# A change to a kernel

A Trainium2 kernel in raw Bass. Each change is traced through the code before it is run; then its result is given, and at the end why.

## The inputs

From the reference program:

~~~python
D_MODEL = 1024
BATCH = 1
SEQ = 512
DEPTH = 2
GRID_W = 64
CTX_LEN = 256
N_MIXERS = 4
RMS_EPS = 1e-6
D_FF = 4 * D_MODEL
GA_HEAD_DIM = 128
GA_N_HEADS = D_MODEL // GA_HEAD_DIM
GA_N_KV = 2
GA_GROUP = GA_N_HEADS // GA_N_KV
ROPE_THETA = 10000.0
Q_BLOCK = 128
HY_ORDER = 2
HY_SHORT = 3
HY_FILTER_HIDDEN = 64
HY_BANDS = 16
HY_EMB = 1 + 2 * HY_BANDS
HY_DECAY_SHORT = 0.3
HY_DECAY_LONG = 1.5
HY_TARGET = 1e-2
SSM_D_INNER = 2 * D_MODEL
SSM_HEAD_DIM = 64
SSM_N_HEADS = SSM_D_INNER // SSM_HEAD_DIM
SSM_GROUPS = 4
SSM_D_STATE = 128
SSM_CONV = 3
SSM_CHUNK = 128
SSM_GN = SSM_GROUPS * SSM_D_STATE
SSM_IN_DIM = 2 * SSM_D_INNER + 2 * SSM_GN + 2 * SSM_N_HEADS
NA_HEAD_DIM = 64
NA_N_HEADS = D_MODEL // NA_HEAD_DIM
NA_KH = 8
NA_KW = 16
kernel_name = 'hybrid_dit_interleaved_prefix_ctx'
~~~

The reference program's inputs, by name, type and shape:

~~~text
x: float32 [1, 512, 1024]
c: float32 [1, 1024]
ctx: float32 [1, 256, 1024]
c_ctx: float32 [1024]
ada_w: float32 [2, 1024, 6144]
ada_b: float32 [2, 6144]
norm_g: float32 [2, 4, 1024]
mlp_w1: float32 [2, 1024, 4096]
mlp_w2: float32 [2, 4096, 1024]
ga_w_in: float32 [1, 1024, 1536]
ga_q_gain: float32 [1, 128]
ga_k_gain: float32 [1, 128]
ga_w_out: float32 [1, 1024, 1024]
hy_w_in: float32 [1, 1024, 3072]
hy_conv_w: float32 [1, 3, 3072]
hy_conv_b: float32 [1, 3072]
hy_f_w1: float32 [1, 33, 64]
hy_f_b1: float32 [1, 64]
hy_f_w2: float32 [1, 64, 64]
hy_f_b2: float32 [1, 64]
hy_f_w3: float32 [1, 64, 4096]
hy_f_freq: float32 [1, 2, 64]
hy_skip: float32 [1, 2, 1024]
hy_w_out: float32 [1, 1024, 1024]
ssm_w_in: float32 [0, 1024, 5184]
ssm_conv_w: float32 [0, 3, 3072]
ssm_conv_b: float32 [0, 3072]
ssm_dt_bias: float32 [0, 2, 32]
ssm_a_log: float32 [0, 2, 32]
ssm_d: float32 [0, 32]
ssm_norm_g: float32 [0, 2048]
ssm_w_out: float32 [0, 2048, 1024]
na_w_in: float32 [0, 1024, 3072]
na_rpb: float32 [0, 16, 15, 31]
na_w_out: float32 [0, 1024, 1024]
~~~

## The kernel

This version passes the check below. Parts that the changes do not touch are left out, as marked.

~~~python
import math
from contextlib import ExitStack
import concourse.bass as bass
import concourse.mybir as mybir
import numpy as np
F32 = mybir.dt.float32
F32R = mybir.dt.float32r
ALU = mybir.AluOpType
ACT = mybir.ActivationFunctionType
AX = mybir.AxisListType
P = 128
D = 1024
KC = D // P
NT = 512
NC = 256
NK = NT + NC
KT = NK // P
HD = 128
NH = 8
NKV = 2
GROUP = NH // NKV
QT = NT // P
EPS = 1e-6
FH = 64
NFEAT = 33
GRID_W = 64
QUARTERS = 4
QKV_ORDER = (0, 1, 2, 3, 8, 9, 4, 5, 6, 7, 10, 11)
QKV_UNITS = len(QKV_ORDER)
UNIT_Q = [QKV_ORDER.index(h) for h in range(NH)]
UNIT_K = [QKV_ORDER.index(NH + g) for g in range(NKV)]
UNIT_V = [QKV_ORDER.index(NH + NKV + g) for g in range(NKV)]
OUT_UNITS = 8
MLP_UNITS = QUARTERS * 16
HY_UNITS = 24
U_QKV = 0
U_OUT0 = U_QKV + QKV_UNITS
U_MLP0 = U_OUT0 + OUT_UNITS
U_HY = U_MLP0 + MLP_UNITS
U_OUT1 = U_HY + HY_UNITS
U_MLP1 = U_OUT1 + OUT_UNITS
UNITS = U_MLP1 + MLP_UNITS
AHEAD = 3
ADA_START = [0, 16, 40]
ADA_RING = 4
ADA_HEAD = 8
ADA_OUT = 24
ADA_ATT = 8
ADA_QUARTER = 16
ADA_ROWS = 80
C_G, C_AB, C_QG, C_KG = 0, 64, 160, 161
C_CW, C_CB, C_SK, C_F = 162, 234, 258, 274
NCOLS = 280
CE, CO, SE, SO, CEI, SEI = range(6)
TWO_PI_A = 6.28125
TWO_PI_B = float(np.float32(2 * math.pi - 6.28125))
TWO_PI_C = float(np.float32(2 * math.pi - 6.28125 - TWO_PI_B))
MAGIC = 12582912.0
def build(nc, xT, ctxT, cT, cols, wpack, ahead, apack, fw1, fw2, fw3, featsT, decay, tables, consts, ropes, fdram, out):
    with ExitStack() as ctx:
        def sb(name, shape, dt=F32, stack=ctx):
            return stack.enter_context(nc.sbuf_tensor(name, shape, dt))
        def sem(name):
            return ctx.enter_context(nc.semaphore(name))
        raw = sb("raw", [P, 2, D])
        with ExitStack() as area:
            ablk = sb("ablk", [P, ADA_RING, 4, NT], F32, area)
        whi = sb("whi", [P, 4, D], F32R)
        wlo = sb("wlo", [P, 4, D], F32R)
        araw = sb("araw", [P, 2, D])
        x = sb("x", [P, KC, NT])
        hhi = sb("hhi", [P, KC, NT], F32R)
        hlo = sb("hlo", [P, KC, NT], F32R)
        ghi = sb("ghi", [P, KC, NT], F32R)
        glo = sb("glo", [P, KC, NT], F32R)
        S = sb("scratch", [P, 12, NT])
        cst = sb("consts", [P, 3, P])
        col = sb("cols", [P, NCOLS])
        cs = sb("cs", [P, KC, 2])
        ce = sb("ce", [P, KC, 2])
        mods = sb("mods", [P, 96 + 16])
        gain = sb("gain", [P, 2, 4, KC])
        gainc = sb("gainc", [P, KC])
        nmax = sb("nmax", [P, 2])
        rsum = sb("rsum", [P, 2])
        rinv = sb("rinv", [P, 2])
        asum = sb("asum", [P, ADA_QUARTER])
        qg = sb("qg", [P, 1])
        rq = sb("rq", [P, NH * QT])
        bmax = sb("bmax", [P, 2])
        epst = sb("eps", [P, 1])
        tap2 = sb("tap2", [P, 2, NT])
        ident, ones, rotm = (cst[:, n, :] for n in range(3))
        y = S[:, 0:KC, :]
        with ExitStack() as area:
            thi = sb("thi", [P, 6, NT], F32R, area)
            tlo = sb("tlo", [P, 6, NT], F32R, area)
            fs = sb("fs", [P, 12, NT], F32, area)
        with ExitStack() as area:
            khi = sb("khi", [P, NKV, NK], F32R, area)
            klo = sb("klo", [P, NKV, NK], F32R, area)
            vhi = sb("vhi", [P, KT, NKV, HD], F32R, area)
            vlo = sb("vlo", [P, KT, NKV, HD], F32R, area)
            phi = sb("phi", [P, 2, KT, 2 * P], F32R, area)
            plo = sb("plo", [P, 2, KT, 2 * P], F32R, area)
        with ExitStack() as area:
            sb("below", [P, 4 * NKV * NK], F32, area)
            chi = sb("chi", [P, KC, NC], F32R, area)
# ... lines 109 to 123 left out
        AB = ctx.enter_context(nc.psum_tensor("bank01", [P, 2, NT], F32))
        B2 = ctx.enter_context(nc.psum_tensor("bank2", [P, NT], F32))
        B3 = ctx.enter_context(nc.psum_tensor("bank3", [P, NT], F32))
        SC = ctx.enter_context(nc.psum_tensor("bank45", [P, 2, NT], F32))
        SD = ctx.enter_context(nc.psum_tensor("bank67", [P, 2, NT], F32))
        SCD = (SC, SD)
# ... lines 130 to 147 left out
        evac_done = sem("evac_done")
# ... lines 149 to 182 left out
        sd_done = sem("sd_done")
        rs_done = sem("rs_done")
        scaled_done = sem("scaled_done")
        x_done = sem("x_done")
        ht_done = sem("ht_done")
        hhi_done = sem("hhi_done")
        h_done = sem("h_done")
        vt_done = sem("vt_done")
        vhi_done = sem("vhi_done")
        vlo_done = sem("vlo_done")
        rq_done = sem("rq_done")
        job_sq = sem("job_sq")
        job_ss = sem("job_ss")
        job_sd = sem("job_sd")
        job_qn = sem("job_qn")
        job_rot = sem("job_rot")
        job_cos = sem("job_cos")
        job_sin = sem("job_sin")
        job_full = sem("job_full")
        job_hi = sem("job_hi")
        job_lo = sem("job_lo")
        score_done = sem("score_done")
        nmax_done = sem("nmax_done")
        exp_done = sem("exp_done")
        rinv_done = sem("rinv_done")
        p_done = sem("p_done")
        pt_done = sem("pt_done")
        phi_done = sem("phi_done")
        plo_done = sem("plo_done")
        pv_done = sem("pv_done")
        ohi_done = sem("ohi_done")
# ... lines 214 to 240 left out
        FPAIR = ((hhi, hlo), (ghi, glo))
        FE = (fs[:, 8, :], fs[:, 9, :])
        FO = (fs[:, 10, :], S[:, 4, :])
        DEC = (fs[:, 11, :], S[:, 9, :])
        GEN = (AB[:, 0, :], AB[:, 1, :], B2[:, :], B3[:, :])
# ... lines 246 to 255 left out
        ROPE = [n for n, job in enumerate(JOBS) if job[3] is not None]
        KJOBS = [n for n, job in enumerate(JOBS) if job[4]]
        def value_of(n):
            _, _, w, r, key, hi, lo = JOBS[n]
            if not key:
                return S[:, UNIT_Q.index(JOBS[n][0]) % 3, :]
            g = KJOBS.index(n) // 2
            return S[:, 6 + g, :] if r is not None else S[:, 3, g * NC:(g + 1) * NC]
        def root_of(n):
            g = KJOBS.index(n) // 2
            return S[:, 8 + g, :] if JOBS[n][3] is not None else tap2[:, 1, g * NC:(g + 1) * NC]
        def key_of(n):
            return KJOBS.index(n) + 1
        def turned_jobs(t):
            return ([(n, job) for n, job in jobs_of(t - 2) if job[4]]
                    + [(n, job) for n, job in jobs_of(t - 1) if not job[4]])
        SCORE = [b[:, :, :].rearrange("p a b -> p (a b)")[:, 0:NK] for b in SCD]
        TRIO = (AB, SC, SD)
        def spread(a):
            return TRIO[a % 3][:, :, :].rearrange("p a b -> p (a b)")[:, 0:NK]
        def score(n):
            return spread(2 * n + 1)
        def turned(m):
            return spread(2 * (m + 3))
        CSQ = fs[:, 0:4, :].rearrange("p a (b n) -> p (a b) n", b=2)
        CRS = tap2[:, 0, 0:NC]
        CTX_STEPS = {1: range(3), 2: range(3, 6), 3: range(6, KC)}
        XH = [S[:, 4 + j % 4, :] for j in range(KC)]
        YC = [y[:, j, :] for j in range(KC)]
        PROB = [S[:, 2 * n:2 * n + 2, :].rearrange("p a b -> p (a b)")[:, 0:NK] for n in range(2)]
        FP, FP_, FQ, FQ_ = (araw[:, n // 2, n % 2 * NT:(n % 2 + 1) * NT] for n in range(4))
        UNIT_RAW = (es[:, 0, :], tap2[:, 0, :])
        UNIT_TAPS = (es[:, 1, :], tap2[:, 1, :])
        SPEC = (S[:, 10, :], es[:, 2, :], S[:, 11, :], S[:, 8, :])
        XC, XC_, XS, XS_ = (S[:, 8 + n, :] for n in range(4))
        def jobs_of(t):
            return [(n, job) for n, job in enumerate(JOBS) if job[0] == t]
        NQ = NH * QT
        STAGES = [(0, 0), (0, 1), (1, 0), (1, 1)]
        BOUND = [(0, 1, 0, 2, 0, 24), (0, 3, 1, 0, 1, 0), (1, 1, 1, 2, 1, 24), (1, 3, None, None, None, None)]
        NORMS_BEFORE = 2
        FCOL = {n: C_F + n for n in range(4)}
        def f(ap):
            return ap.bitcast(F32)
        aline = araw[0:2, :, :].rearrange("p a b -> p (a b)")
        crow = S[:, 6:8, :].rearrange("p a b -> p (a b)")
        def arow_slot(k, early=False):
            if k < 2:
                return araw[:, k, :]
            if early:
                return S[:, 4 + 2 * k:6 + 2 * k, :].rearrange("p a b -> p (a b)")
            return amore[:, k - 2, :]
        def gcol(l, n, j):
            return gain[:, l, n, j:j + 1]
        def shift(l, t, j, v=0):
            return mods[:, 96 * v + 48 * l + t + j:96 * v + 48 * l + t + j + 1]
        class Own:
            def __init__(self, eng, s):
                self.eng, self.s, self.n = eng, s, 0
            def __call__(self, ins):
                self.wait(self.mark(ins))
            def mark(self, ins):
                self.n += 1
                ins.then_inc(self.s, 1)
                return self.n
            def wait(self, n):
                self.eng.wait_ge(self.s, n)
        def complex_product(own, op, t, c, s, fp, fq):
            m = own.mark(op(t, c, fp, ALU.mult))
            own.wait(m)
            m = own.mark(op(c, c, fq, ALU.mult))
            n = own.mark(op(fp, s, fp, ALU.mult))
            own.wait(m)
            m = own.mark(op(fq, s, fq, ALU.mult))
            own.wait(n)
            last = op(c, c, fp, ALU.add)
            return m, last
        @block.sync
        def _(sp):
            sp.dma_start(cst[:, :, :], consts).then_inc(small_in, 16)
            sp.dma_start(col[:, :], cols).then_inc(small_in, 16)
            sp.dma_start(cs[:, :, :], cT).then_inc(small_in, 16)
# ... lines 338 to 341 left out
            def load_head(b):
                if b >= ADA_RING:
                    sp.wait_ge(ahead_used, b - ADA_RING + 1)
                sp.dma_start(ablk[:, b % ADA_RING, :, :], ahead[b]).then_inc(ahead_in[b % ADA_RING], 16)
# ... lines 346 to 350 left out
            def load_decay(n):
                q, tt = divmod(n, 4)
                if n >= 2:
                    sp.wait_ge(gen_used, 2 * n - 2)
                sp.dma_start(DEC[n % 2], decay[q // 2, tt]).then_inc(decay_in[n % 2], 16)
            def load_unit(u, s):
                sp.wait_ge(hi_done, u - 1)
                sp.wait_ge(lo_done, u - 1)
                sp.dma_start(raw[:, s, :], wpack[u]).then_inc(raw_in[s], 16)
# ... lines 360 to 384 left out
            def load_units(u0, u1):
                if u0 % 2:
                    load_unit(u0, 1)
                    u0 += 1
                with sp.Fori(0, (u1 - u0) // 2) as i:
                    for s in range(2):
                        load_unit(u0 + 2 * i + s, s)
                if u1 % 2:
                    load_unit(u1 - 1, 0)
            load_units(4, U_OUT0 + 5)
            sp.wait_ge(job_lo, len(JOBS))
            def load_row(r, k, used=None, early=False):
                if used is not None:
                    sp.wait_ge(arow_done, used)
                sp.dma_start(arow_slot(k, early), apack[r]).then_inc(arow_in[k], 16)
# ... lines 400 to 410 left out
            def load_quarter(q, rows):
                for s in range(16):
                    load_unit(U_MLP0 + 5 + 16 * q + s, (s + 1) % 2)
                    if s < rows:
                        r = ADA_OUT + ADA_QUARTER * q + s
                        load_row(r + ADA_RING, s % ADA_RING, r + 1)
# ... lines 417 to 426 left out
        def _(pool):
            nc.gpsimd.memset(epst[:, :], EPS).then_inc(eps_set, 1)
            def x_squares(j):
                dst = S[:, 6 + (j == 0), :]
                ins = nc.gpsimd.tensor_tensor(dst, x[:, j, :], x[:, j, :], ALU.mult)
                if j:
                    own(ins)
                    ins = nc.gpsimd.tensor_tensor(S[:, 7, :], S[:, 7, :], S[:, 6, :], ALU.add)
                ins.then_inc(xsq_done, 1)
                pool.wait_ge(xsq_done, j + 1)
            own = Own(pool, own_pool)
            pool.wait_ge(acol_done, 16)
            pool.dma_start(araw[:, :, 0:NT], ropes).then_inc(rope_in, 16)
            pool.wait_ge(x_in, 16)
            pool.wait_ge(fmlp_done, 2)
            for j in range(KC):
                x_squares(j)
            for m in (6, 7):
                pool.wait_ge(fodd_done, 12 + 4 * (m - 5))
                pool.wait_ge(filt_out, 16 * m)
                for n, (a, b, op) in enumerate(((tap2[:, 0, :], S[:, 10, :], ALU.add),
                                                (tap2[:, 0, :], S[:, 10, :], ALU.subtract),
                                                (tap2[:, 1, :], S[:, 11, :], ALU.add),
                                                (S[:, 11, :], tap2[:, 1, :], ALU.subtract))):
                    nc.gpsimd.tensor_tensor(S[:, n, :], a, b, op).then_inc(fout_done, 1)
            def y_squares(b):
                for j in range(KC):
                    if b == 0 and j in (0, 2, 4):
                        third = j // 2
                        if third:
                            pool.wait_ge(tlo_done, third + 1)
                        else:
                            pool.wait_ge(arow_done, ADA_ATT)
                        pool.dma_start(S[:, 8:10, :], tables[:, 2 * third:2 * third + 2, :]).then_inc(table2_in, 16)
                    if b % 2 == 0:
                        pool.wait_ge(evac_done, (U_OUT0, U_OUT1)[b // 2] + j + 1)
                    else:
                        pool.wait_ge(y_done, b // 2 * 32 + 24 + j + 1)
                    dst = S[:, 10 + (j == 0), :]
                    ins = nc.gpsimd.tensor_tensor(dst, y[:, j, :], y[:, j, :], ALU.mult)
                    if 0 < j < KC - 1:
                        own(ins)
                        ins = nc.gpsimd.tensor_tensor(S[:, 11, :], S[:, 11, :], S[:, 10, :], ALU.add)
                    ins.then_inc(ysq_done, 1)
                    pool.wait_ge(ysq_done, b * KC + j + 1)
            def x_pairs(b):
                for i in range(KC // 2):
                    pool.wait_ge(sq_done, b * KC + 2 * i + 2)
                    nc.gpsimd.tensor_tensor(y[:, 2 * i, :], y[:, 2 * i, :], y[:, 2 * i + 1, :],
                                            ALU.add).then_inc(pair_done, 1)
            y_squares(0)
            x_pairs(0)
            pool.wait_ge(h_done, 3 * KC)
            nc.gpsimd.memset(y, 0.0).then_inc(y_zero, 1)
            pool.wait_ge(g_done, 32)
            y_squares(1)
            x_pairs(1)
            pool.wait_ge(arow_done, ADA_ROWS)
            def load_spectrum(m):
                o, c = STAGES[m // 2]
                if m:
                    pool.wait_ge(filt_used, m)
                else:
                    pool.wait_ge(filt_out, 8 * 16)
                pool.dma_start(araw[:, :, :].rearrange("p a (b n) -> p (a b) n", b=2),
                               fdram[2 * (2 * c + o) + m % 2]).then_inc(filt_in, 16)
# ... lines 493 to 495 left out
            x_pairs(2)
            pool.wait_ge(h_done, 5 * KC)
            nc.gpsimd.memset(y, 0.0).then_inc(y_zero, 1)
            pool.wait_ge(g_done, 64)
            y_squares(3)
        @block.scalar
        def _(act):
            own = Own(act, own_act)
            A = nc.scalar.activation
            def prep(u, s, r):
                act.wait_ge(raw_in[r], (u - r) * 8 + 16)
                if not isinstance(u, int) or u >= 4:
                    act.wait_ge(unit_done, u - 3)
                A(whi[:, s, :], raw[:, r, :], ACT.Copy).then_inc(hi_done, 1)
            def operand_hi(k, hi, l, t, v, buf, js):
                for j in js:
                    act.wait_ge(ht_done, k * KC + j + 1)
                    A(hi[:, j, :], buf[j], ACT.Identity, bias=shift(l, t, j, v)).then_inc(hhi_done, 1)
            act.wait_ge(small_in, 96)
            A(ce[:, :, :], cs[:, :, :], ACT.Exp, scale=-1.0).then_inc(silu_e, 1)
# ... lines 516 to 521 left out
            def filter_his(n):
                q, tt = divmod(n, 4)
                hi = FPAIR[q % 2][0]
                if q >= 2:
                    act.wait_ge(fdft_done, 2 * (q - 1))
                if tt == 0:
                    act.wait_ge(row0_done, q + 1)
                else:
                    act.wait_ge(gen_used, 2 * n + 1)
                A(hi[:, tt, :], FE[n % 2], ACT.Copy).then_inc(eo_hi, 1)
                act.wait_ge(gen_used, 2 * n + 2)
                A(hi[:, 4 + tt, :], FO[n % 2], ACT.Copy).then_inc(eo_hi, 1)
            def ada_line(c):
                act.wait_ge(ahead_used, 2 * c + 2)
                A(aline[:, c * NT:(c + 1) * NT], SCD[c // 2][0:2, c % 2, :], ACT.Copy).then_inc(aline_done, 1)
            def filter_odds(m):
                act.wait_ge(fdft_done, m + 1)
                if m:
                    act.wait_ge(fout_done, 4 * m)
                A(S[:, 10, :], SC[:, 1, :], ACT.Copy).then_inc(fodd_done, 1)
                A(S[:, 11, :], SD[:, 1, :], ACT.Copy).then_inc(fodd_done, 1)
                if m >= 6:
                    A(tap2[:, 0, :], SC[:, 0, :], ACT.Copy).then_inc(fodd_done, 1)
                    A(tap2[:, 1, :], SD[:, 0, :], ACT.Copy).then_inc(fodd_done, 1)
# ... lines 546 to 567 left out
            def value_his(t):
                for n, (_, ps, w, r, key, hi, lo) in turned_jobs(t):
                    if r is None:
                        act.wait_ge(job_qn, key_of(n))
                    else:
                        act.wait_ge(job_full, r + 1)
                    A(hi, S[:, 10 + r % 2, :] if r is not None else value_of(n), ACT.Copy).then_inc(job_hi, 1)
# ... lines 575 to 649 left out
            def out_units(u0):
                for j in range(OUT_UNITS):
                    u = u0 + j
                    prep(u + AHEAD, (j + AHEAD) % 4, (j + AHEAD) % 2)
                    act.wait_ge(unit_done, u + 1)
                    A(y[:, j, :], AB[:, j % 2, :], ACT.Copy).then_inc(evac_done, 1)
                    if u0 == U_OUT0 and j in (1, 3, 5):
                        third = j // 2
                        act.wait_ge(table2_in, 16 * (third + 1))
                        A(t2hi[:, 2 * third:2 * third + 2, :], S[:, 8:10, :], ACT.Copy).then_inc(thi_done, 1)
# ... lines 660 to 703 left out
            def hy_unit(n):
                u = U_HY + n
                act.wait_ge(unit_done, u + 1)
                if n >= 2:
                    act.wait_ge(tap_done, n - 1)
                A(UNIT_RAW[n % 2], AB[:, n % 2, :], ACT.Copy).then_inc(evac_done, 1)
                act.wait_ge(evac_done, u + 1)
                centre = y[:, n, :] if n < KC else UNIT_TAPS[n % 2]
                A(centre, UNIT_RAW[n % 2], ACT.Identity, scale=col[:, C_CW + 24 + n:C_CW + 25 + n],
                  bias=col[:, C_CB + n:C_CB + n + 1]).then_inc(centre_done, 1)
            def hy_prep(n):
                u = U_HY + n + AHEAD
                prep(u, u % 4, u % 2)
# ... lines 717 to 719 left out
            def z_hi(k):
                for tt in range(4):
                    act.wait_ge(zt_done, 4 * k + tt + 1)
                    A(zhi[:, tt, :], SCD[tt // 2][:, tt % 2, :], ACT.Copy).then_inc(zhi_done, 1)
            def skip(k):
                o, c = STAGES[k]
                for j in range(4 * c, 4 * c + 4):
                    A(y[:, j, :], y[:, j, :], ACT.Copy,
                      scale=col[:, C_SK + 8 * o + j:C_SK + 8 * o + j + 1]).then_inc(skip_done, 1)
            def odd_halves(m):
                act.wait_ge(dft_done, m + 1)
                if m:
                    act.wait_ge(spec_lo, 4 * m)
                A(S[:, 9, :], SC[:, 1, :], ACT.Copy).then_inc(odd_done, 1)
                A(S[:, 10, :], SD[:, 1, :], ACT.Copy).then_inc(odd_done, 1)
            def spectrum_hi(m):
                if m % 2 == 0 and m:
                    act.wait_ge(inv_done, 2 * m)
                for i, e in enumerate((0, 2, 1, 3)):
                    act.wait_ge(spec_full, 4 * m + i + 1)
                    A(ghi[:, 2 * e + m % 2, :], SPEC[e], ACT.Copy).then_inc(spec_hi, 1)
# ... lines 741 to 767 left out
            def z3_his(j):
                A(ghi[:, j, :], y[:, j, :], ACT.Copy).then_inc(z3_hi, 1)
# ... lines 770 to 785 left out
        def _(dve):
            own = Own(dve, own_dve)
            TT = nc.vector.tensor_tensor
            STT = nc.vector.scalar_tensor_tensor
            TS = nc.vector.tensor_scalar
            def prep(u, s, r):
                dve.wait_ge(hi_done, u + 1)
                TT(wlo[:, s, :], raw[:, r, :], f(whi[:, s, :]), ALU.subtract).then_inc(lo_done, 1)
            def inverse_root(nb, dst, w):
                dve.wait_ge(sd_done, nb + 1)
                nc.vector.reciprocal(dst[:, 0:w], dst[:, 0:w]).then_inc(rs_done, 1)
                dve.wait_ge(rs_done, nb + 1)
            def operand(k, src, buf, rs, gains, hi, lo, l, t, v, js):
                w = hi.shape[2]
                def lo_part(j):
                    dve.wait_ge(hhi_done, k * KC + j + 1)
                    STT(lo[:, j, :], buf[j], shift(l, t, j, v), f(hi[:, j, :]), ALU.add,
                        ALU.subtract).then_inc(h_done, 1)
# ... lines 804 to 821 left out
                def scaled(dst, m, g, v=0):
                    at = 96 * v + 48 * l + 8 * m
                    return STT(dst, mods[:, at:at + 8], 1.0, col[:, C_G + 8 * g:C_G + 8 * g + 8], ALU.add, ALU.mult)
                def gated(ll, m, n):
                    at = 48 * ll + 8 * m
                    g = C_G + 8 * (4 * ll + n)
                    return TT(gain[:, ll, n, :], mods[:, at:at + 8], col[:, g:g + 8], ALU.mult)
# ... lines 829 to 870 left out
            def filter_tile(n):
                tt = n % 4
                dve.wait_ge(decay_in[n % 2], 16 * (n // 2 + 1))
                for d, dst in enumerate((FE[n % 2], FO[n % 2])):
                    dve.wait_ge(gen_done, 2 * n + d + 1)
                    if n >= 2:
                        dve.wait_ge(eo_lo, 2 * n - 3 + d)
                    TT(dst, GEN[(2 * n + d) % 4], DEC[n % 2], ALU.mult).then_inc(gen_used, 1)
                if tt == 0:
                    dve.wait_ge(gen_used, 2 * n + 2)
# ... lines 881 to 884 left out
            def filter_los(n):
                q, tt = divmod(n, 4)
                hi, lo = FPAIR[q % 2]
                dve.wait_ge(eo_hi, 2 * n + 1)
                TT(lo[:, tt, :], FE[n % 2], f(hi[:, tt, :]), ALU.subtract).then_inc(eo_lo, 1)
                dve.wait_ge(eo_hi, 2 * n + 2)
                TT(lo[:, 4 + tt, :], FO[n % 2], f(hi[:, 4 + tt, :]), ALU.subtract).then_inc(eo_lo, 1)
            def filter_outs(m):
                dve.wait_ge(fodd_done, 2 * m + 2)
                if m:
                    dve.wait_ge(filt_out, 16 * m)
                TT(S[:, 0, :], SC[:, 0, :], S[:, 10, :], ALU.add).then_inc(fout_done, 1)
                TT(S[:, 1, :], SC[:, 0, :], S[:, 10, :], ALU.subtract).then_inc(fout_done, 1)
                TT(S[:, 2, :], SD[:, 0, :], S[:, 11, :], ALU.add).then_inc(fout_done, 1)
                TT(S[:, 3, :], S[:, 11, :], SD[:, 0, :], ALU.subtract).then_inc(fout_done, 1)
            for q in range(4):
# ... lines 901 to 913 left out
            prep(1, 1, 1)
            def value_lo(n, full, hi, lo):
                dve.wait_ge(job_hi, n + 1)
                TT(lo, full, f(hi), ALU.subtract).then_inc(job_lo, 1)
            prep(2, 2, 0)
            for t in range(QKV_UNITS + 2):
# ... lines 920 to 923 left out
                if t in CTX_STEPS:
                    operand(1, ctxs, [ctxs[:, j, :] for j in range(KC)], CRS, gainc, chi, clo, 0, 0, 1, CTX_STEPS[t])
                for n, (u, ps, w, r, key, hi, lo) in turned_jobs(t):
                    if r is None:
                        continue
                    value, full = value_of(n), S[:, 10 + r % 2, :]
                    if key:
                        dve.wait_ge(job_qn, key_of(n))
                    else:
                        dve.wait_ge(evac_done, u + 1)
                    if r == 0:
                        dve.wait_ge(rope_in, 16)
                    if r >= 2:
                        dve.wait_ge(job_lo, ROPE[r - 2] + 1)
                    TT(full, value, araw[:, 0, 0:NT], ALU.mult).then_inc(job_cos, 1)
                    dve.wait_ge(job_rot, r + 1)
                    dve.wait_ge(job_cos, r + 1)
                    TT(value, B3[:, :], araw[:, 1, 0:NT], ALU.mult).then_inc(job_sin, 1)
                    dve.wait_ge(job_sin, r + 1)
                    TT(full, full, value, ALU.add).then_inc(job_full, 1)
                for n, (u, ps, w, r, key, hi, lo) in jobs_of(t - 1):
                    if not key:
                        continue
                    dve.wait_ge(job_sd, n + 1)
                    root, value = root_of(n), value_of(n)
                    own(nc.vector.reciprocal(root, root))
                    dve.wait_ge(evac_done, t)
                    STT(value, value, col[:, C_KG:C_KG + 1], root, ALU.mult, ALU.mult).then_inc(job_qn, 1)
                for n, (_, ps, w, r, key, hi, lo) in turned_jobs(t):
                    value_lo(n, S[:, 10 + r % 2, :] if r is not None else value_of(n), hi, lo)
                if t - 1 in UNIT_V:
                    g = UNIT_V.index(t - 1)
                    dve.wait_ge(vhi_done, g + 1)
                    for half in range(2):
                        ps = AB[:, half, 0:3 * P].rearrange("p (a b) -> p a b", a=3)
# ... lines 959 to 962 left out
            for k in range(KC):
                TS(S[:, 4 + k // 4, k % 4 * P:(k % 4 + 1) * P], ident, ce[:, k, 0:1], None,
                   ALU.mult).then_inc(cdiag_done, 1)
            def o_lo(m):
                dve.wait_ge(ohi_done, m + 1)
                cols_ = slice((m % 2) * 2 * P, (m % 2 + 1) * 2 * P)
                TT(hlo[:, m // 2, cols_], (B2, B3)[m % 2][:, 0:2 * P], f(hhi[:, m // 2, cols_]), ALU.subtract).then_inc(olo_done, 1)
            def ada_row(k, loads, dst, early=False):
                dve.wait_ge(arow_in[k], 16 * loads)
                slot = arow_slot(k, early)
                nc.vector.tensor_tensor_reduce(slot, slot, crow if early else crow1[:, :], 1.0, 0.0, ALU.mult, ALU.add,
                                               dst).then_inc(arow_done, 1)
            for n in range(NQ + 5):
                m = n - 2
                if 0 <= m < NQ:
# ... lines 978 to 980 left out
                    own(nc.vector.reciprocal(rinv[:, m % 2:m % 2 + 1], rsum[:, m % 2:m % 2 + 1]))
                    TS(PROB[m % 2], PROB[m % 2], rinv[:, m % 2:m % 2 + 1], None, ALU.mult).then_inc(p_done, 1)
                m = n - 3
                if 0 <= m < NQ:
# ... lines 985 to 988 left out
                if n < NQ:
# ... lines 990 to 992 left out
                    nc.vector.tensor_reduce(out=nmax[:, n % 2:n % 2 + 1], in_=score(n), op=ALU.max,
                                            axis=AX.X, negate=True).then_inc(nmax_done, 1)
                if n >= 6 and n % 2 == 0:
                    o_lo((n - 6) // 2)
# ... lines 997 to 1001 left out
            def boundary(b):
# ... lines 1003 to 1005 left out
                for j in range(KC + 1):
                    if j < KC:
                        STT(y[:, j, :], y[:, j, :], gcol(lg, ng, j), S[:, 8, :], ALU.mult,
                            ALU.mult).then_inc(scaled_done, 1)
                    if j:
                        dve.wait_ge(scaled_done, KC * b + j)
                        TT(x[:, j - 1, :], x[:, j - 1, :], y[:, j - 1, :], ALU.add).then_inc(x_done, 1)
                if b == 3:
                    return
                inverse_root(nb + 1, S[:, 9, :], NT)
                dve.wait_ge(x_done, KC * (b + 1))
                operand(b + 2, x, YC, S[:, 9, :], gain[:, lo_, no_, :], hhi, hlo, ls, ts, 0, range(KC))
            def quarter(l, q, last=False):
                u0 = (U_MLP0, U_MLP1)[l] + 16 * q
                c0 = l * 32 + 8 * q
                rows = 0 if l else ADA_QUARTER if not last else ADA_ROWS - ADA_OUT - (QUARTERS - 1) * ADA_QUARTER
                def modulate(s):
                    if s < rows:
                        ada_row(s % ADA_RING, 7 + 4 * q + s // ADA_RING, asum[:, s:s + 1])
# ... lines 1025 to 1064 left out
            def hy_unit(n):
                dve.wait_ge(centre_done, n + 1)
                raw_unit = UNIT_RAW[n % 2]
                dst = y[:, n, :] if n < KC else UNIT_TAPS[n % 2]
                own(STT(dst[:, 1:NT], raw_unit[:, 0:NT - 1], col[:, C_CW + n:C_CW + n + 1], dst[:, 1:NT],
                        ALU.mult, ALU.add))
                ins = STT(dst[:, 0:NT - 1], raw_unit[:, 1:NT], col[:, C_CW + 48 + n:C_CW + 49 + n], dst[:, 0:NT - 1],
                          ALU.mult, ALU.add)
                if n >= KC:
                    own(ins)
                    ins = TT(y[:, n % KC, :], y[:, n % KC, :], dst, ALU.mult)
                ins.then_inc(tap_done, 1)
            def spectrum_sums(m):
                dve.wait_ge(odd_done, 2 * m + 2)
                if m:
                    dve.wait_ge(spec_lo, 4 * m)
                c = own.mark(TT(XC, SC[:, 0, :], XC_, ALU.add))
                s = own.mark(TT(XS_, XS, SD[:, 0, :], ALU.subtract))
                own.wait(c)
                c = own.mark(TT(XC_, SC[:, 0, :], XC_, ALU.subtract))
                own.wait(s)
                s = TT(XS, SD[:, 0, :], XS, ALU.add)
                own.wait(c)
                s.then_inc(spec_free, 1)
# ... lines 1089 to 1104 left out
            def spectrum_ends(m):
                e2, e3 = es[:, 2, :], es[:, 3, :]
                TT(SPEC[0], e2, e3, ALU.add).then_inc(spec_full, 1)
                TT(SPEC[2], XC, XC_, ALU.add).then_inc(spec_full, 1)
                dve.wait_ge(spec_full, 4 * m + 1)
                TT(SPEC[1], e2, e3, ALU.subtract).then_inc(spec_full, 1)
                dve.wait_ge(spec_full, 4 * m + 2)
                TT(SPEC[3], XC, XC_, ALU.subtract).then_inc(spec_full, 1)
                for i, e in enumerate((0, 2, 1, 3)):
                    dve.wait_ge(spec_hi, 4 * m + i + 1)
                    TT(glo[:, 2 * e + m % 2, :], SPEC[e], f(ghi[:, 2 * e + m % 2, :]),
                       ALU.subtract).then_inc(spec_lo, 1)
            def hy_prep(n):
                u = U_HY + n + AHEAD
                prep(u, u % 4, u % 2)
# ... lines 1120 to 1122 left out
            def z_los(k):
                for tt in range(4):
                    dve.wait_ge(zhi_done, 4 * k + tt + 1)
                    TT(zlo[:, tt, :], SCD[tt // 2][:, tt % 2, :], f(zhi[:, tt, :]), ALU.subtract).then_inc(zlo_done, 1)
            def conv(k, i):
                j = 4 * STAGES[k][1] + i
                dve.wait_ge(inv_done, 4 * k + i + 1)
                dve.wait_ge(skip_done, 4 * k + i + 1)
                v = y[:, j, :].rearrange("p (m two) -> p two m", two=2)
                STT(v, (B2, B3)[i % 2][:, :].rearrange("p (two m) -> p two m", two=2), 1.0 / 512, v,
                    ALU.mult, ALU.add).then_inc(conv_done, 1)
            def z3_los(j):
                dve.wait_ge(z3_hi, 2 * (j % 4) + j // 4 + 1)
                TT(glo[:, j, :], y[:, j, :], f(ghi[:, j, :]), ALU.subtract).then_inc(z3_lo, 1)
# ... lines 1137 to 1188 left out
        def _(pe):
            mm = nc.tensor.matmul
            def mm3(o, lh, ll, rh, rl, first, last):
                mm(o, lh, rh, start=first, stop=False)
                mm(o, lh, rl, start=False, stop=False)
                return mm(o, ll, rh, start=False, stop=last)
            def unit_ready(u):
                pe.wait_ge(hi_done, u + 1)
                pe.wait_ge(lo_done, u + 1)
                if not isinstance(u, int) or u >= 2:
                    pe.wait_ge(evac_done, u - 1)
            def unit(u, s, o, hi, lo, chunk_ready=None):
                unit_ready(u)
                for k in range(KC):
                    if chunk_ready:
                        chunk_ready(k)
                    w = slice(k * P, (k + 1) * P)
                    ins = mm3(o, whi[:, s, w], wlo[:, s, w], hi[:, k, :], lo[:, k, :], k == 0, k == KC - 1)
                return ins
            pe.wait_ge(small_in, 96)
            mm(B2[0:FH, :], S[0:NFEAT, 10, 0:FH], S[0:NFEAT, 6, :], start=True, stop=True).then_inc(fmlp_done, 1)
            def ada_block(c):
                for b in (2 * c, 2 * c + 1):
                    pe.wait_ge(ahead_in[b % ADA_RING], 16 * (b // ADA_RING + 1))
                    for i in range(4):
                        k = 4 * (b % 2) + i
                        ins = mm(SCD[c // 2][0:2, c % 2, :], ce[:, k, :], ablk[:, b % ADA_RING, i, :],
                                 start=k == 0, stop=k == KC - 1)
                    ins.then_inc(ahead_used, 1)
            def ada_columns(c):
                pe.wait_ge(aline_done, c + 1)
                for i in range(4 * c, 4 * c + 4):
                    nc.tensor.transpose(SC[:, 0, 2 * i:2 * i + 2], aline[:, i * P:(i + 1) * P],
                                        cst[0:2, 0, 0:2]).then_inc(acol_done, 1)
            pe.wait_ge(silu_done, 1)
            ada_block(0)
            pe.wait_ge(sin_done, 1)
            mm(B2[0:FH, :], S[0:FH, 10, FH:2 * FH], S[0:FH, 7, :], start=True, stop=True).then_inc(fmlp_done, 1)
            ada_block(1)
            pe.wait_ge(sin_done, 2)
            pe.wait_ge(w3_in, 16)
            pe.wait_ge(w3_done, 4)
            def filter_tile(n):
                q, tt = divmod(n, 4)
                for d in range(2):
                    i = 2 * n + d
                    if i >= 4:
                        pe.wait_ge(gen_used, i - 3)
                    mm(GEN[i % 4], S[0:FH, 8, tt * P:(tt + 1) * P], fs[0:FH, (2 * (q % 2) + d) * 2 + q // 2, :],
                       start=True, stop=True).then_inc(gen_done, 1)
            def filter_dft(m):
                q, ft = divmod(m, 2)
# ... lines 1241 to 1268 left out
            pe.wait_ge(xsq_done, KC)
            mm(B2[:, :], ones, S[:, 7, :], start=True, stop=True).then_inc(xss_done, 1)
            filter_dft(6)
            filter_dft(7)
            for t in range(QKV_UNITS + 2):
                if t in UNIT_Q:
                    unit(t, t % 4, AB[:, t % 2, :], hhi, hlo,
                         (lambda k: pe.wait_ge(h_done, k + 1)) if t == 0 else None).then_inc(unit_done, 1)
                    if t == 0:
                        pe.wait_ge(csq_done, 1)
                        pe.wait_ge(sd_done, 1)
                        for j in range(KC):
                            mm(B2[:, 0:NC], ones, CSQ[:, j, :], start=j == 0, stop=j == KC - 1).then_inc(css_done, 1)
                elif t < QKV_UNITS:
                    first = t == UNIT_K[0]
                    if first:
                        pe.wait_ge(fodd_done, 20)
                    ps = SCD[(UNIT_K if t in UNIT_K else UNIT_V).index(t)]
                    unit(t, t % 4, ps[:, 0, :], hhi, hlo)
                    unit(t, t % 4, ps[:, 1, 0:NC], chi, clo,
                         (lambda k: pe.wait_ge(h_done, KC + k + 1)) if first else None).then_inc(unit_done, 1)
                if t - 1 in UNIT_V:
                    g = UNIT_V.index(t - 1)
                    pe.wait_ge(evac_done, t)
                    if g:
                        pe.wait_ge(vlo_done, 2 * g)
                    for kt in range(KT):
                        ins = nc.tensor.transpose(AB[:, kt // 3, kt % 3 * P:(kt % 3 + 1) * P],
                                                  vt[:, g, kt * P:(kt + 1) * P], ident)
                    ins.then_inc(vt_done, 1)
                for n, (u, ps, w, r, key, hi, lo) in turned_jobs(t):
                    if r is not None:
                        if key:
                            pe.wait_ge(job_qn, key_of(n))
                        else:
                            pe.wait_ge(evac_done, u + 1)
                        if r:
                            pe.wait_ge(job_sin, r)
                        mm(B3[:, :], rotm, value_of(n), start=True, stop=True).then_inc(job_rot, 1)
                for n, (_, ps, w, r, key, hi, lo) in jobs_of(t - 1):
                    pe.wait_ge(job_sq, n + 1)
                    if n:
                        pe.wait_ge(job_sd, n)
                    else:
                        pe.wait_ge(sd_done, 2)
                    if key:
                        mm(B2[:, 0:w], ones, S[:, 4 + n % 2, 0:w], start=True, stop=True).then_inc(job_ss, 1)
                        continue
                    for qt in range(QT):
                        ins = mm(B2[:, qt:qt + 1], S[:, 4 + n % 2, qt * P:(qt + 1) * P], ones[:, 0:1],
                                 start=True, stop=True)
                    ins.then_inc(job_ss, 1)
            def prob_values(m):
                pe.wait_ge(plo_done, 2 * m + 2)
                if m == 0:
                    pe.wait_ge(crow_done, 2)
                if m >= 2:
                    pe.wait_ge(olo_done, m - 1)
                g = m // 2 // GROUP
                for kt in range(KT):
                    ins = mm3((B2, B3)[m % 2][:, 0:2 * P], vhi[:, kt, g, :], vlo[:, kt, g, :],
                              phi[:, m % 2, kt, :], plo[:, m % 2, kt, :], kt == 0, kt == KT - 1)
                ins.then_inc(pv_done, 1)
            for n in range(NQ + 4):
# ... lines 1333 to 1340 left out
                if n < NQ:
# ... lines 1342 to 1351 left out
                    mm3(score(n)[:, NT:NK], ghi[:, h, w], glo[:, h, w], khi[:, g, NT:NK], klo[:, g, NT:NK],
                        True, True).then_inc(score_done, 1)
                if n == 1:
                    pe.wait_ge(cdiag_done, KC)
                    mm(B2[:, :], ones, S[:, 4, :], start=True, stop=True)
                    mm(B3[:, :], ones, S[:, 5, :], start=True, stop=True).then_inc(csum_done, 1)
                if n >= 5 and n % 2 == 1:
                    prob_values((n - 5) // 2)
            def boundary(b):
# ... lines 1361 to 1364 left out
                pe.wait_ge(ysq_done, KC * (b + 1))
                mm(B2[:, :], ones, S[:, 10, :], start=False, stop=True).then_inc(yss_done, 1)
                if b == 3:
                    return
                pe.wait_ge(sd_done, nb + 1)
                for i in range(KC // 2):
                    pe.wait_ge(pair_done, KC // 2 * b + i + 1)
                    mm(B2[:, :], ones, y[:, 2 * i, :], start=i == 0, stop=i == KC // 2 - 1).then_inc(ss_done, 1)
            def out_units(u0, hi, lo, ready):
                with pe.Fori(0, OUT_UNITS // 4) as i:
                    for s in range(4):
                        unit(u0 + 4 * i + s, s, AB[:, s % 2, :], hi, lo,
                             ready if s == 0 else None).then_inc(unit_done, 1)
            def quarter(l, q):
                u0 = (U_MLP0, U_MLP1)[l] + 16 * q
                c0 = l * 32 + 8 * q
                for j in range(8):
                    unit(u0 + j, j % 4, AB[:, j % 2, :], hhi, hlo,
                         (lambda k: pe.wait_ge(h_done, (2 + 2 * l) * KC + k + 1)) if j == 0 else None
                         ).then_inc(unit_done, 1)
                for j in range(8):
                    unit(u0 + 8 + j, j % 4, AB[:, j % 2, :], ghi, glo,
                         (lambda k: pe.wait_ge(g_done, c0 + k + 1)) if j == 0 else None).then_inc(unit_done, 1)
# ... lines 1388 to 1393 left out
            def hy_unit(n):
                u = U_HY + n
                unit(u, u % 4, AB[:, n % 2, :], hhi, hlo,
                     (lambda k: pe.wait_ge(h_done, 3 * KC + k + 1)) if n == 0 else None).then_inc(unit_done, 1)
            for n in range(4):
                hy_unit(n)
            def transposes(k):
                if k:
                    pe.wait_ge(spec_free, 2 * k)
                for i in range(4):
                    pe.wait_ge(tap_done, 4 * k + i + 1)
                    for tt in range(4):
                        at = tt // 2 + 256 * (tt % 2)
                        ins = nc.tensor.transpose(SCD[tt // 2][:, tt % 2, i * P:(i + 1) * P],
                                                  y[:, 4 * STAGES[k][1] + i, at:at + 255:2], ident)
                        if i == 3:
                            ins.then_inc(zt_done, 1)
# ... lines 1411 to 1453 left out
                if k < 4:
                    forward(k, 1)
                if k:
                    inverse(k - 1, 3)
                for s in range(2 if k == 0 else k == 4, 4):
                    hy_unit(n + s)
            out_units(U_OUT1, ghi, glo, lambda k: pe.wait_ge(z3_lo, 2 * (k % 4) + k // 4 + 1))
            boundary(2)
            with pe.Fori(0, QUARTERS) as q:
                quarter(1, q)
            boundary(3)
def even_first(n):
    return np.concatenate([np.arange(0, n, 2), np.arange(1, n, 2)])
def shape_tables():
    f32 = np.float32
    q = P // 4
    rot = np.zeros((P, P), f32)
    for o in range(P):
        quarter, r = divmod(o, q)
        rot[(quarter ^ 1) * q + r, o] = -1.0 if quarter % 2 == 0 else 1.0
    consts = np.stack([np.eye(P, dtype=f32), np.ones((P, P), f32), rot], axis=1)
    t = np.arange(NT)
    nf = HD // 4
    inv = (f32(10000.0) ** (-np.arange(nf, dtype=f32) / f32(nf))).astype(f32)
    ar = (t // GRID_W).astype(f32)[None] * inv[:, None]
    ac = (t % GRID_W).astype(f32)[None] * inv[:, None]
    ang = np.concatenate([ar, ar, ac, ac], axis=0)
    ropes = np.stack([np.cos(ang), np.sin(ang)], axis=1).astype(f32)
    tl = np.linspace(0.0, 1.0, NT, dtype=f32)
    w = (f32(2.0 * math.pi) * np.arange(NT, dtype=f32) / f32(NT)).astype(f32)
    bands = np.linspace(1e-4, 15, 16, dtype=f32)
    bw = (bands[:, None] * w[None]).astype(f32)
    feats = np.concatenate([tl[None], np.cos(bw), -np.sin(bw)], axis=0).astype(f32)
    deltas = np.abs(np.linspace(math.log(1e-2) / 0.3, math.log(1e-2) / 1.5, D, dtype=f32))
    window = np.exp(-tl[:, None] * deltas[None]).astype(f32)
    order = even_first(NT)
    window = window[order].reshape(4, P, 2, NT).transpose(2, 0, 1, 3)
    k = np.arange(256)[None]
    m = np.arange(256)[:, None]
    even = np.pi * (2 * k + 1) * (2 * m) / 1024.0
    odd = np.pi * (2 * k + 1) * (2 * m + 1) / 1024.0
    kinds = [np.cos(even), np.cos(odd), np.sin(even), np.sin(odd), np.cos(even).T, np.sin(even).T]
    tables = np.stack([a.astype(f32).reshape(2, P, 256).transpose(1, 0, 2).reshape(P, 512) for a in kinds], axis=1)
    return consts, ropes, np.ascontiguousarray(feats[:, order]), np.ascontiguousarray(window), tables
def units_of(w):
    n = w.shape[1] // P
    return w.reshape(KC, P, n, P).transpose(2, 1, 0, 3).reshape(n, P, D)
def kernel(**inputs):
# ... lines 1502 to 1505 left out
    def mlp_units(l):
        w1, w2 = a["mlp_w1"][l], a["mlp_w2"][l]
        parts = []
        for q in range(QUARTERS):
            parts += [units_of(w1[:, q * D:(q + 1) * D]), units_of(w2[q * D:(q + 1) * D])]
        return parts
# ... lines 1512 to 1516 left out
    def chunks(v):
        return v.reshape(-1, P).T
# ... lines 1519 to 1529 left out
    consts, ropes, feats, window, tables = shape_tables()
# ... lines 1531 to 1540 left out
    args = [nc.dram_tensor(f"in_{k}", v.shape, F32, kind="ExternalInput").ap() for k, v in arrays.items()]
    args.append(nc.dram_tensor("spectra", [8, P, 4, NT], F32, kind="Internal").ap())
    args.append(nc.dram_tensor("outT", [KC, P, NT], F32, kind="ExternalOutput").ap())
# ... lines 1544 to 1548 left out
~~~

## The check

Each version is built for the chip and then run in the instruction-level simulator with its race detector on. The run must end, and the outputs must be finite and agree with the reference within bounds. A version can fail by a data race, a semaphore race, a deadlock, NaN or inf, wrong values, a read of memory that it has not written, or a refusal by the build. The simulator fills memory that was never written with NaN and refuses most reads of bytes that still belong to an earlier tile.

## Change 1, to the kernel above

~~~diff
--- before.py
+++ after.py
@@ -74,7 +74,7 @@
         ghi = sb("ghi", [P, KC, NT], F32R)
         glo = sb("glo", [P, KC, NT], F32R)
         S = sb("scratch", [P, 12, NT])
-        cst = sb("consts", [P, 3, P])
+        cst = sb("consts", [P, 2, P])
         col = sb("cols", [P, NCOLS])
         cs = sb("cs", [P, KC, 2])
         ce = sb("ce", [P, KC, 2])
@@ -90,7 +90,7 @@
         bmax = sb("bmax", [P, 2])
         epst = sb("eps", [P, 1])
         tap2 = sb("tap2", [P, 2, NT])
-        ident, ones, rotm = (cst[:, n, :] for n in range(3))
+        ident, ones = (cst[:, n, :] for n in range(2))
         y = S[:, 0:KC, :]
         with ExitStack() as area:
             thi = sb("thi", [P, 6, NT], F32R, area)
@@ -195,7 +195,7 @@
         job_ss = sem("job_ss")
         job_sd = sem("job_sd")
         job_qn = sem("job_qn")
-        job_rot = sem("job_rot")
+        rot_in = sem("rot_in")
         job_cos = sem("job_cos")
         job_sin = sem("job_sin")
         job_full = sem("job_full")
@@ -278,7 +278,8 @@
         def turned(m):
             return spread(2 * (m + 3))
         CSQ = fs[:, 0:4, :].rearrange("p a (b n) -> p (a b) n", b=2)
-        CRS = tap2[:, 0, 0:NC]
+        CRS = tap2[:, 1, 0:NC]
+        ROTATED = (tap2[:, 0, :], S[:, 9, :])
         CTX_STEPS = {1: range(3), 2: range(3, 6), 3: range(6, KC)}
         XH = [S[:, 4 + j % 4, :] for j in range(KC)]
         YC = [y[:, j, :] for j in range(KC)]
@@ -449,6 +450,21 @@
                                                 (tap2[:, 1, :], S[:, 11, :], ALU.add),
                                                 (S[:, 11, :], tap2[:, 1, :], ALU.subtract))):
                     nc.gpsimd.tensor_tensor(S[:, n, :], a, b, op).then_inc(fout_done, 1)
+            for t in range(QKV_UNITS + 2):
+                for n, (u, ps, w, r, key, hi, lo) in turned_jobs(t):
+                    if r is None:
+                        continue
+                    if key:
+                        pool.wait_ge(job_qn, key_of(n))
+                    else:
+                        pool.wait_ge(evac_done, u + 1)
+                    if r >= 2:
+                        pool.wait_ge(job_full, r - 1)
+                    q = P // 4
+                    for o in range(4):
+                        i = o ^ 1
+                        pool.dma_start(ROTATED[r % 2][o * q:(o + 1) * q, :],
+                                       value_of(n)[i * q:(i + 1) * q, :]).then_inc(rot_in, 16)
             def y_squares(b):
                 for j in range(KC):
                     if b == 0 and j in (0, 2, 4):
@@ -936,11 +952,11 @@
                     if r >= 2:
                         dve.wait_ge(job_lo, ROPE[r - 2] + 1)
                     TT(full, value, araw[:, 0, 0:NT], ALU.mult).then_inc(job_cos, 1)
-                    dve.wait_ge(job_rot, r + 1)
+                    dve.wait_ge(rot_in, 64 * (r + 1))
+                    TT(ROTATED[r % 2], ROTATED[r % 2], araw[:, 1, 0:NT], ALU.mult).then_inc(job_sin, 1)
                     dve.wait_ge(job_cos, r + 1)
-                    TT(value, B3[:, :], araw[:, 1, 0:NT], ALU.mult).then_inc(job_sin, 1)
                     dve.wait_ge(job_sin, r + 1)
-                    TT(full, full, value, ALU.add).then_inc(job_full, 1)
+                    TT(full, full, ROTATED[r % 2], ALU.add).then_inc(job_full, 1)
                 for n, (u, ps, w, r, key, hi, lo) in jobs_of(t - 1):
                     if not key:
                         continue
@@ -1296,15 +1312,6 @@
                         ins = nc.tensor.transpose(AB[:, kt // 3, kt % 3 * P:(kt % 3 + 1) * P],
                                                   vt[:, g, kt * P:(kt + 1) * P], ident)
                     ins.then_inc(vt_done, 1)
-                for n, (u, ps, w, r, key, hi, lo) in turned_jobs(t):
-                    if r is not None:
-                        if key:
-                            pe.wait_ge(job_qn, key_of(n))
-                        else:
-                            pe.wait_ge(evac_done, u + 1)
-                        if r:
-                            pe.wait_ge(job_sin, r)
-                        mm(B3[:, :], rotm, value_of(n), start=True, stop=True).then_inc(job_rot, 1)
                 for n, (_, ps, w, r, key, hi, lo) in jobs_of(t - 1):
                     pe.wait_ge(job_sq, n + 1)
                     if n:
@@ -1466,19 +1473,15 @@
     return np.concatenate([np.arange(0, n, 2), np.arange(1, n, 2)])
 def shape_tables():
     f32 = np.float32
-    q = P // 4
-    rot = np.zeros((P, P), f32)
-    for o in range(P):
-        quarter, r = divmod(o, q)
-        rot[(quarter ^ 1) * q + r, o] = -1.0 if quarter % 2 == 0 else 1.0
-    consts = np.stack([np.eye(P, dtype=f32), np.ones((P, P), f32), rot], axis=1)
+    side = np.where(np.arange(P) // (P // 4) % 2 == 0, -1.0, 1.0).astype(f32)[:, None]
+    consts = np.stack([np.eye(P, dtype=f32), np.ones((P, P), f32)], axis=1)
     t = np.arange(NT)
     nf = HD // 4
     inv = (f32(10000.0) ** (-np.arange(nf, dtype=f32) / f32(nf))).astype(f32)
     ar = (t // GRID_W).astype(f32)[None] * inv[:, None]
     ac = (t % GRID_W).astype(f32)[None] * inv[:, None]
     ang = np.concatenate([ar, ar, ac, ac], axis=0)
-    ropes = np.stack([np.cos(ang), np.sin(ang)], axis=1).astype(f32)
+    ropes = np.stack([np.cos(ang), np.sin(ang) * side], axis=1).astype(f32)
     tl = np.linspace(0.0, 1.0, NT, dtype=f32)
     w = (f32(2.0 * math.pi) * np.arange(NT, dtype=f32) / f32(NT)).astype(f32)
     bands = np.linspace(1e-4, 15, 16, dtype=f32)
~~~

### Trace

1. The diff in order.
   - `cst` goes from [P, 3, P] to [P, 2, P], and `rotm` is gone; `ident` and `ones` keep indices 0 and 1.
   - Semaphore `job_rot` becomes `rot_in`.
   - `CRS` moves from `tap2[:, 0, 0:NC]` to `tap2[:, 1, 0:NC]`. New `ROTATED = (tap2[:, 0, :], S[:, 9, :])`.
   - Pool gains a loop of four 32-partition DMAs per rope job, each adding 16 to `rot_in`.
   - DVE waits on `rot_in`, multiplies `ROTATED` in place by the sine table, and adds it to `full`.
   - PE loses the rotation matmul into B3 and its waits on `job_qn`, `evac_done` and `job_sin`.
   - Host: `consts` has two planes, and the sine rows carry a sign `side`.

2. Arithmetic of the rotation. The old matrix gave output quarter `o` the rows of quarter `o ^ 1`, with -1 where `o` is even. The DMAs copy rows `i*q` with `i = o ^ 1` to rows `o*q`, q = 32, and `side` is -1 for even quarters by output partition. o=0 takes rows 32–63 with sign -1; o=3 takes rows 64–95 with sign +1. The same values result, so F is closed here. The host `consts` shape [P, 2, P] matches `cst`, and `cst[0:2, 0, 0:2]` still indexes plane 0.

3. Operand legality. Source and destination are F32 in SBUF, with plain partition slices and no cast. The DMAs are issued from Pool, and no PSUM is involved. The DVE product has both inputs and its output from partition 0. SBUF use shrinks by 512 bytes per partition.

4. Order of rope jobs. `QKV_ORDER` puts queries at units 0–3 and 6–9, keys at units 4 and 5. `turned_jobs(t)` turns queries one step after their unit and keys two steps after. The visiting order is q at t=1,2,3,4, key 0 at t=6, key 1 then unit 6 at t=7, and units 7–9 at t=8–10. That agrees with r = 0..9 if `JOBS` is listed in unit order; its construction is left out. Pool and DVE walk the same list, so `64*(r+1)` names the right total, 640 at the last trip.

5. Does `CRS` at `tap2[:, 1, 0:256]` collide with `root_of` for the context key job g=0, which has the same bytes? That root belongs to unit 4, whose context matmuls take `h_done, KC + k + 1`, so operand 1 is finished by then and `CRS` has been read. This closes. The earlier use of `tap2[:, 1, :]` is Pool's reads in the m=6,7 outputs; the wait ahead of the write to `CRS` is in left-out lines, so nothing is claimed.

6. Does `S[:, 9, :]` collide with `root_of` for key 1, also `S[:, 9, :]`? Before the root is written, r=3 has used the slot; `value_his(4)` waits `job_full` ≥ 4 on ACT, ahead of any later root that ACT writes. Job r=5 then writes `S[:, 9, :]` by DMA after `pool.wait_ge(job_qn, key_of(n))`, met when the STT that read the root has finished. Closed.

7. First DMA into `tap2[:, 0, :]`: Pool itself read it in the m=7 `fout`. The DMA waits `evac_done` ≥ 1. Unit 0 is evacuated into `S[:, 0, :]`, which the spectrum output also used; the guarding wait on that evacuation is left out. After the last job, the early row loads and `y_squares` tables reuse `S[:, 8:10, :]`, but the row loads stand behind `sp.wait_ge(job_lo, len(JOBS))`, which follows each `job_full` through `job_hi`. Closed at that end.

8. Slot reuse of `ROTATED`. Job r waits `job_full, r - 1`: r=2 needs 1, that is job 0's final add; r=9 needs 8, job 7's. The buffer is free by then. On DVE the in-place product marks `job_sin`, and the add waits `job_cos` and `job_sin` at r+1. The data order of each buffer holds.

9. The same two-deep scheme lets jobs r and r+1 be in flight together. Which increments can meet `dve.wait_ge(rot_in, 64 * (r + 1))`? Take r=0: Pool issues four DMAs after `evac_done` ≥ 1. For r=1 the only gate is `evac_done` ≥ 2; the `r >= 2` wait is skipped. Nothing printed makes evacuation of unit 1 wait for DVE's first `rot_in` wait. PE's unit 1 does not need job 0, and the removed PE rotation was the step that took the jobs one by one.

10. So `rot_in` can hold, say, 48 plus part of job 0's last DMA, and the remainder from job 1's first. The Trainium skill's DMA page says that a DMA's engines finish independently, and that two DMAs in flight sharing a semaphore can let a wait pass before the earlier has landed; it asks for one semaphore per in-flight slot. Being on one Pool queue gives no completion order. DVE would then read `tap2[:, 0, :]` before its rows have arrived.

11. Could ACT's own order close it? `value_his(1)` waits `job_full` ≥ 1. If it stood before the evacuation of unit 1, `evac_done` = 2 would imply job 0 done. The ACT loop is left out, so this remains the one way out. On PE, unit t is issued before the work of `turned_jobs(t)` was, which makes evacuation first the likelier order but does not prove it.

12. Middle trips. r=4 waits `job_qn` ≥ 1, produced by DVE at t=5 after r=3: ordered. r=5 needs key 1's `job_qn` from t=6, after r=4's turn in DVE order: ordered. r=6 is a query again, gated by `evac_done` ≥ 7 and `job_full` ≥ 5, which covers r=4 but not r=5. r=9 needs `job_full` ≥ 8, covering r=7 but not r=8. The overlap question is the same for r=1,2,3 and 6–9.

13. Other multi-buffer loads in this kernel, `raw_in[s]`, `decay_in[n % 2]`, `ahead_in[b % ADA_RING]` and `arow_in[k]`, keep a semaphore per slot; `rot_in` is single over two slots. Within one job the four DMAs sharing it do no harm, since the wait asks for their whole sum.

14. Deadlock: Pool's new waits look to `evac_done`, `job_qn` and `job_full`, all of earlier work, and the later `y_squares(0)` follows all ten jobs. No cycle is visible.

15. Weighing: arithmetic, shapes and slot reuse hold. The fault met first is the shared `rot_in`: the wait for 64 can be met by increments of job 0 or of job 1. The stale read of `ROTATED` is its consequence. The forecast is a semaphore race, with doubt only from the unseen ACT order.

Verdict before the run: it fails with a semaphore race (chance of passing: 25 in 100).

### Result

The version failed with a semaphore race.

~~~text
SemaphoreRace: Pool (I-606) increments semaphore 176:rot_in from 64 to 80 and is not ordered after DVE (I-3050)'s wait for it >= 64, which can be met by Pool (I-601) (incremented it to 16), Pool (I-602) (incremented it to 32), Pool (I-603) (incremented it to 48), Pool (I-604) (incremented it to 64) and also by Pool (I-602) (incremented it to 32), Pool (I-603) (incremented it to 48), Pool (I-604) (incremented it to 64) and this update: on hardware the wait may pass after either.
~~~

## Trying a fix

Steps 9 and 10 found this: `I-601` to `I-604` are job 0's four DMAs, and `I-606`, which raises `rot_in` from 64 to 80, is job 1's first. It can replace `I-601` in DVE's wait (`I-3050`) for 64. Each `ROTATED` slot needs its own semaphore.

~~~diff
--- before.py
+++ after.py
@@ -196,5 +196,5 @@
         job_sd = sem("job_sd")
         job_qn = sem("job_qn")
-        rot_in = sem("rot_in")
+        rot_in = [sem(f"rot_in{n}") for n in range(2)]
         job_cos = sem("job_cos")
         job_sin = sem("job_sin")
@@ -465,5 +465,5 @@
                         i = o ^ 1
                         pool.dma_start(ROTATED[r % 2][o * q:(o + 1) * q, :],
-                                       value_of(n)[i * q:(i + 1) * q, :]).then_inc(rot_in, 16)
+                                       value_of(n)[i * q:(i + 1) * q, :]).then_inc(rot_in[r % 2], 16)
             def y_squares(b):
                 for j in range(KC):
@@ -953,5 +953,5 @@
                         dve.wait_ge(job_lo, ROPE[r - 2] + 1)
                     TT(full, value, araw[:, 0, 0:NT], ALU.mult).then_inc(job_cos, 1)
-                    dve.wait_ge(rot_in, 64 * (r + 1))
+                    dve.wait_ge(rot_in[r % 2], 64 * (r // 2 + 1))
                     TT(ROTATED[r % 2], ROTATED[r % 2], araw[:, 1, 0:NT], ALU.mult).then_inc(job_sin, 1)
                     dve.wait_ge(job_cos, r + 1)
~~~

Job r waits for `job_full` at r - 1, which follows DVE's `rot_in` wait for job r - 2, so increments on one slot's semaphore are ordered. Five jobs per slot give 64 to 320, matching `r // 2 + 1`. One more semaphore is taken, likely within the 256 on the core, of which some are reserved. The remaining doubt is a hidden data race: the moved `CRS` and the reuse of `tap2[:, 0, :]` and the query values rest on left-out waits. Chance of passing: 77 in 100.

The patched version passed the check.

The run confirms that a semaphore per `ROTATED` slot cures the race: a slot's next copies stand behind `job_full`, so behind its last wait. Jobs r and r + 1 may still overlap, and nothing of the change is given up but one more semaphore. The run shows no data race over `CRS` or `tap2[:, 0, :]`, though not which left-out waits guard them; it was not made on a chip. The printed lines show no other place to mend.

## Why change 1 failed

The deciding rule is the check's own: an increment that a wait did not count, and that can replace one that it counted, must be ordered after that wait, or after the increments that the wait counted. Job 1's copies were ordered after neither. The Trainium skill's DMA page gives the ground for it on the chip. Before the change, PE's `pe.wait_ge(job_sin, r)` kept `job_rot` from running ahead of DVE's wait. DVE could now multiply a stale quarter of `tap2[:, 0, :]`; that harm is possible on a chip and was not tried on one.

The trace in hindsight. The verdict before the run was right, and steps 9 and 10 decided it. Step 11 rested on the left-out ACT order; the result settles that this order does not put job 1's copies after job 0's wait. Steps 5 and 7 also left guards unseen. The patched version, with the same buffers, passed, so those guards brought no fault in the simulator, and steps 6 and 14, which found none, stand. The trace named no second fault, and the run showed none.

To carry over. When DMAs replace an engine step that took jobs one by one, check whether the next job's copies can start before the wait on the previous job's; if they can, and both slots share one semaphore, one cure is to give each slot its own and find the wait that holds back a slot's reuse.
